# A change to a kernel

A Trainium2 kernel in Tile. Each change is traced through the code before it is run; then its result is given, and at the end why.

## The inputs

From the reference program:

~~~python
D_MODEL = 1024
BATCH = 1
SEQ = 256
DEPTH = 2
N_MIXERS = 4
PLE_DIM = 256
ALPHA = (2 * DEPTH) ** 0.25
BETA = (8 * DEPTH) ** -0.25
LN_EPS = 1e-5
RMS_EPS = 1e-6
FOX_HEADS = 16
FOX_HEAD_DIM = D_MODEL // FOX_HEADS
Q_BLOCK = 128
LRU_WIDTH = 1280
LRU_BLOCKS = 10
LRU_BLOCK_DIM = LRU_WIDTH // LRU_BLOCKS
LRU_CONV = 4
LRU_C = 8.0
CONF_KERNEL = 31
GDN_HEADS = 8
GDN_HEAD_DIM = D_MODEL // GDN_HEADS
GDN_CONV = 4
GDN_CHUNK = 64
D_FF = 2816
N_EXPERTS = 8
TOP_K = 2
D_EXPERT = 3584
MOE_BLOCK = 256
N_FOX = len(range(0, DEPTH, N_MIXERS))
N_LRU = len(range(1, DEPTH, N_MIXERS))
N_CONV = len(range(2, DEPTH, N_MIXERS))
N_GDN = len(range(3, DEPTH, N_MIXERS))
N_DENSE = len(range(0, DEPTH, 2))
N_MOE = len(range(1, DEPTH, 2))
kernel_name = "hybrid_fox_rglru_conformer_gdn_moe_trunk"
~~~

The reference program's inputs, by name, type and shape:

~~~text
x: float32 [1, 256, 1024]
p: float32 [2, 1, 256, 256]
ln_mix_g: float32 [2, 1024]
ln_mix_b: float32 [2, 1024]
ln_ffn_g: float32 [2, 1024]
ln_ffn_b: float32 [2, 1024]
ple_w: float32 [2, 256, 1024]
ple_gate_w: float32 [2, 1024, 1024]
fox_w_in: float32 [1, 1024, 3088]
fox_b_f: float32 [1, 16]
fox_w_out: float32 [1, 1024, 1024]
lru_w_in: float32 [1, 1024, 2560]
lru_conv_w: float32 [1, 4, 1280]
lru_conv_b: float32 [1, 1280]
lru_w_a: float32 [1, 10, 128, 128]
lru_b_a: float32 [1, 1280]
lru_w_x: float32 [1, 10, 128, 128]
lru_b_x: float32 [1, 1280]
lru_lambda: float32 [1, 1280]
lru_w_out: float32 [1, 1280, 1024]
cv_w_in: float32 [0, 1024, 2048]
cv_b_in: float32 [0, 2048]
cv_dw_w: float32 [0, 31, 1024]
cv_dw_b: float32 [0, 1024]
cv_ln_g: float32 [0, 1024]
cv_ln_b: float32 [0, 1024]
cv_w_out: float32 [0, 1024, 1024]
cv_b_out: float32 [0, 1024]
gdn_w_in: float32 [0, 1024, 4112]
gdn_conv_w: float32 [0, 4, 3072]
gdn_a_log: float32 [0, 8]
gdn_dt_bias: float32 [0, 8]
gdn_norm_g: float32 [0, 128]
gdn_w_out: float32 [0, 1024, 1024]
ffn_w_gu: float32 [1, 1024, 5632]
ffn_w_down: float32 [1, 2816, 1024]
moe_w_router: float32 [1, 1024, 8]
moe_b_router: float32 [1, 8]
moe_w_gu: float32 [1, 8, 1024, 7168]
moe_w_down: float32 [1, 8, 3584, 1024]
~~~

## The kernel

This version passes the check below. Parts that the changes do not touch are left out, as marked.

~~~python
from contextlib import ExitStack
import concourse.bass as bass
import concourse.tile as tile
from concourse import mybir
from concourse._compat import with_exitstack
F32 = mybir.dt.float32
F32R = mybir.dt.float32r
BF16 = mybir.dt.bfloat16
I32 = mybir.dt.int32
U32 = mybir.dt.uint32
AF = mybir.ActivationFunctionType
ALU = mybir.AluOpType
AX = mybir.AxisListType
PSUM = bass.MemoryType.PSUM
P = 128
S = 256
NT = S // P
D = 1024
KD = D // P
ALPHA = 4 ** 0.25
LN_EPS = 1e-5
HEADS = 16
DH = 64
D_FF = 2816
PLE = 256
LRU_W = 1280
LRU_B = LRU_W // P
N_EXP = 8
D_EXP = 3584
NG = D_EXP // 512
CAP = 128
NEG = -1.0e30
N_RAW = 6
N_PIECE = 4
N_SLAB = 16
LATE_STEP = N_EXP * NG - 1
class Stream:
    def __init__(self, nc, pool, slab):
        self.nc, self.pool, self.slab = nc, pool, slab
        self.todo, self.raws, self.parts = [], [], []
        self.used = 0
        self.limit = None
        self.n_raw, self.n_slab, self.where = N_RAW, 0, []
    def add(self, src, lo=None, loads=1, split=True):
        self.todo.append((src, lo or self.nc.vector, loads, split))
    def room(self, n_raw, n_slab):
        self.n_raw, self.n_slab = n_raw, n_slab
        self.ahead()
    def lend(self, pool, tag):
        self._load_one("lent", pool.tile([P, 2048], F32, tag=tag, name=f"raw{len(self.raws)}", bufs=1))
    def _load_one(self, where="raw", tile_=None):
        i = len(self.raws)
        src, _, loads, _ = self.todo[i]
        m, n = src.shape[1:]
        half = m // 2
        if where == "slab":
            halves, loads = [self.slab([P, half, n]) for _ in range(2)], 2
        else:
            if tile_ is None:
                tile_ = self.pool.tile([P, 2048], F32, tag="raw", name=f"raw{i}", bufs=N_RAW)
# ... lines 61 to 69 left out
    def split_into(self, alloc, n):
        for _ in range(n):
            while len(self.raws) * 2 <= len(self.parts):
                self._load_one()
            self._split_one(alloc)
    def _split_one(self, alloc=None):
        nc, n = self.nc, len(self.parts)
        i, q = divmod(n, 2)
        src, lo_engine, _, split = self.todo[i]
# ... lines 79 to 81 left out
        half = src.shape[1] // 2
        shape = [P, half, src.shape[2]]
        if alloc is None:
            hi = self.pool.tile(shape, F32R, tag="whi", name=f"whi{n}", bufs=N_PIECE)
            lo = self.pool.tile(shape, F32R, tag="wlo", name=f"wlo{n}", bufs=N_PIECE)
# ... lines 87 to 94 left out
    def ahead(self):
        n = len(self.todo)
        while len(self.raws) < n:
            waiting = self.where[self.used + N_PIECE // 2:]
            if waiting.count("raw") < self.n_raw:
                self._load_one()
            elif waiting.count("slab") < self.n_slab:
                self._load_one("slab")
            else:
# ... lines 104 to 109 left out
    def take_raw(self):
        self.ahead()
        halves, self.raws[self.used] = self.raws[self.used], None
        self.used += 1
        return halves
    def take(self):
        self.ahead()
        i = 2 * self.used
        halves = self.parts[i], self.parts[i + 1]
        self.parts[i] = self.parts[i + 1] = None
        half = self.todo[self.used][0].shape[1] // 2
        self.used += 1
        def w(k):
            hi, lo = halves[k // half]
            return hi[:, k % half, :], lo[:, k % half, :]
        return w
@with_exitstack
def hybrid_trunk_kernel(ctx: ExitStack, tc: tile.TileContext, x, p, ln_mix_g, ln_mix_b, ln_ffn_g, ln_ffn_b,
# ... lines 128 to 131 left out
    V, A, T, G = nc.vector, nc.scalar, nc.tensor, nc.gpsimd
    consts = ctx.enter_context(tc.tile_pool(name="consts", bufs=1))
    keep = ctx.enter_context(tc.tile_pool(name="keep", bufs=1))
    wpool = ctx.enter_context(tc.tile_pool(name="wpool", bufs=1))
    ps = ctx.enter_context(tc.tile_pool(name="ps", bufs=1, space=PSUM))
    act = ctx.enter_context(tc.tile_pool(name="act", bufs=1))
    uid = [0]
    def nm(s):
        uid[0] += 1
        return f"{s}_{uid[0]}"
    def bank(tag):
        return ps.tile([P, 512], F32, tag=tag, name=nm(tag), bufs={"acc": 4, "mm": 2, "tr": 2}[tag])
    def slab(shape, dt=F32):
        return act.tile(shape, dt, tag="slab", name=nm("slab"), bufs=N_SLAB)
    def x_tile():
        return keep.tile([P, D], F32, tag="x", name=nm("x"), bufs=4)
    def aux(shape, dt=F32, tag="aux"):
        return keep.tile(shape, dt, tag=tag, name=nm(tag), bufs=1)
    HALF = [slice(0, 512), slice(512, 1024)]
    TOK = [slice(0, P), slice(P, 2 * P)]
    ws = Stream(nc, wpool, slab)
    def cols(w, c, n=256):
        return w[:, c:c + n].rearrange("(k p) n -> p k n", p=P)
    def rows(w, r):
        return w[r:r + 2 * P, :].rearrange("(k p) n -> p k n", p=P)
    def moe_cols(e, up, j, h):
        c = up * D_EXP + 512 * j
        return moe_w_gu[0, e][512 * h:512 * (h + 1), c:c + 512].rearrange("(k p) n -> p k n", p=P)
    def add_ple(i):
        ws.add(rows(ple_w[i], 0), split=False)
    def add_gate(i):
        for c in range(4):
            ws.add(cols(ple_gate_w[i], 256 * c), None if c > 1 else G)
    for g in range(2):
        for part in range(3):
            for c in range(2):
                ws.add(cols(fox_w_in[0], part * D + g * 512 + c * 256), loads=1 if g + part + c else 2)
    for c in range(4):
        ws.add(rows(fox_w_out[0], 256 * c))
    add_ple(0)
    NJ = D_FF // 256
    for j in range(NJ):
        ws.add(cols(ffn_w_gu[0], 256 * j), None if j else G)
        ws.add(cols(ffn_w_gu[0], D_FF + 256 * j))
        if 0 < j < NJ - 1:
# ... lines 177 to 184 left out
    for j in range(5):
        ws.add(rows(lru_w_out[0], 256 * j), None if j else G)
    LAST = N_EXP * NG
    def add_gu(s, up):
        if s < LAST:
            ws.add(moe_cols(s // NG, up, s % NG, 0), None if s + up else G)
            ws.add(moe_cols(s // NG, up, s % NG, 1), None if s + up else G)
    def add_down(s):
        if s:
            e, j = divmod(s - 1, NG)
            ws.add(rows(moe_w_down[0, e], 512 * j))
            ws.add(rows(moe_w_down[0, e], 512 * j + 256), loads=2 if s == LAST else 1)
    add_ple(1)
    for s in range(LAST + 1):
# ... lines 199 to 206 left out
    for tb in range(NT):
        t = x_tile()
        for n in range(2):
            nc.sync.dma_start(t[:, HALF[n]], x[0, TOK[tb], HALF[n]])
        xcur.append(t)
    wf_raw = consts.tile([P, KD, HEADS], F32, name="wf_raw")
    nc.sync.dma_start(wf_raw, fox_w_in[0][:, 3 * D:].rearrange("(k p) n -> p k n", p=P))
    bf = consts.tile([HEADS, 1], F32, name="bf")
    A.dma_start(bf, fox_b_f.rearrange("o h -> h o"))
    diff_i = consts.tile([P, P], I32, name="diff_i")
    G.iota(diff_i, pattern=[[1, P]], base=0, channel_multiplier=-1)
    ident = consts.tile([P, P], F32, name="ident")
    V.tensor_scalar(ident, diff_i, 0.0, None, op0=ALU.is_equal)
    ident_r = consts.tile([P, P], F32R, name="ident_r")
    V.tensor_scalar(ident_r, diff_i, 0.0, None, op0=ALU.is_equal)
    ident_b = consts.tile([P, P], BF16, name="ident_b")
    V.tensor_scalar(ident_b, diff_i, 0.0, None, op0=ALU.is_equal)
    fox = x_tile()
    triu_ones, fzT, cT, ncT = (fox[:, S * i:S * (i + 1)] for i in range(4))
    fzT, cT, ncT = fzT[0:HEADS, :], cT[0:HEADS, :], ncT[0:HEADS, :]
    V.memset(triu_ones, 1.0)
    V.tensor_scalar(triu_ones[:, 0:P], diff_i, 0.0, None, op0=ALU.is_ge)
    before = consts.tile([P, P], BF16, name="before")
    V.tensor_scalar(before, diff_i, 0.0, None, op0=ALU.is_gt)
    ones_b = consts.tile([P, P], BF16, name="ones_b")
    V.memset(ones_b, 1.0)
    maskc = consts.tile([P, P], BF16, name="maskc")
    V.tensor_scalar(maskc, diff_i, 0.0, NEG, op0=ALU.is_gt, op1=ALU.mult)
    slot_i = consts.tile([P, P], I32, name="slot_i")
    G.iota(slot_i, pattern=[[1, P]], base=0, channel_multiplier=0)
    slots = consts.tile([P, P], F32, name="slots")
    V.tensor_copy(slots, slot_i)
    slots1 = consts.tile([P, P], F32, name="slots1")
    V.tensor_scalar_add(slots1, slot_i, 1.0)
    nhalf = consts.tile([P, 1], F32, name="nhalf")
    G.memset(nhalf, -0.5)
    def splits_after(*ins):
        with ExitStack() as st:
            for i in ins:
                st.enter_context(tc.issue_after(i.ins))
            ws.limit = None
            ws.ahead()
    def transposed(get, tb, dst):
        b = bank("tr")
        for k in range(4):
            T.transpose(b[:, k * P:(k + 1) * P], get(k), ident)
        bv = b.rearrange("p (k t) -> p k t", k=4)
        hi, lo = dst
        return (A.copy(hi[:, :, TOK[tb]], bv),
                V.tensor_sub(lo[:, :, TOK[tb]], bv, hi[:, :, TOK[tb]].bitcast(F32)))
    def new_xT():
        return [(slab([P, 4, S], F32R), slab([P, 4, S], F32R)) for _ in range(2)]
    def x_transpose(xt, tb, dst, half=None):
        for h in range(2) if half is None else (half,):
            ins = transposed(lambda k: xt[:, h * 512 + k * P:h * 512 + (k + 1) * P], tb, dst[h])
        return ins
    def mm3(o, lh, ll, rh, rl, first, last):
        T.matmul(o, lh, rh, start=first, stop=False)
        T.matmul(o, lh, rl, start=False, stop=False)
        return T.matmul(o, ll, rh, start=False, stop=last)
    def tok_cols(o, xT, w, tb, k0=0, nk=KD, first=True, last=True):
        for k in range(nk):
            xh, xl = xT[(k0 + k) // 4]
            kk = (k0 + k) % 4
            mm3(o, xh[:, kk, TOK[tb]], xl[:, kk, TOK[tb]], *w(k), first and k == 0, last and k == nk - 1)
    def feat_cols(o, xT, w, c, k0=0, nk=KD, first=True, last=True):
        sl = slice(c * P, (c + 1) * P)
        for k in range(k0, k0 + nk):
            xh, xl = xT[k // 4]
            hi, lo = w(k)
            ins = mm3(o, hi[:, sl], lo[:, sl], xh[:, k % 4, :], xl[:, k % 4, :],
                      first and k == k0, last and k == k0 + nk - 1)
        return ins
    def row_chunks(accs, parts, tb, first, last, by_half=False):
        n_p = len(parts)
        order = [(q, n) for q in range(n_p) for n in range(2)]
        for q, n in sorted(order, key=lambda t: t[1]) if by_half else order:
            yh, yl, w = parts[q]
            for k in range(2):
                hi, lo = w(k)
                mm3(accs[n], yh[:, k, TOK[tb]], yl[:, k, TOK[tb]], hi[:, HALF[n]], lo[:, HALF[n]],
                    first and q == 0 and k == 0, last and q == n_p - 1 and k == 1)
    ln_gb = {}
    def load_ln(key, g, b, tiles=None):
        if tiles is None:
            t = aux([P, 2, D])
            tiles = t[:, 0, :], t[:, 1, :]
        for t, v in zip(tiles, (g, b)):
            nc.sync.dma_start(t, v.rearrange("(o d) -> o d", o=1).broadcast_to([P, D]))
        ln_gb[key] = tiles
    def norm_stats(t, n, st):
        V.bn_stats(st[:, n, :], t[:, HALF[n]])
    def norm_apply(t, st, key):
        g, b = ln_gb[key]
        mv = keep.tile([P, 2], F32, tag="lnmv", name=nm("lnmv"), bufs=2)
        V.bn_aggr(mv, st)
        rstd = keep.tile([P, 1], F32, tag="lnrs", name=nm("lnrs"), bufs=2)
        G.tensor_scalar_add(rstd, mv[:, 1:2], LN_EPS)
        ins = G.tensor_tensor(rstd, rstd, nhalf, op=ALU.pow)
        for ns in HALF:
            V.scalar_tensor_tensor(t[:, ns], t[:, ns], mv[:, 0:1], g[:, ns], op0=ALU.subtract, op1=ALU.mult)
        for ns in HALF:
            V.scalar_tensor_tensor(t[:, ns], t[:, ns], rstd, b[:, ns], op0=ALU.mult, op1=ALU.add)
        return ins
    def new_stats():
        return keep.tile([P, 2, 6], F32, tag="lnst", name=nm("lnst"), bufs=2)
    def residual_norm(accs, xt, key):
        t, st = x_tile(), new_stats()
        for n in range(2):
            V.scalar_tensor_tensor(t[:, HALF[n]], xt[:, HALF[n]], ALPHA, accs[n], op0=ALU.mult, op1=ALU.add)
            norm_stats(t, n, st)
        return t, norm_apply(t, st, key)
    def p_load(i):
        ts = []
        for tb in range(NT):
            t = keep.tile([P, PLE], F32, tag="praw", name=nm("praw"), bufs=2)
            nc.sync.dma_start(t, p[i, 0, TOK[tb], :])
            ts.append(t)
        return ts
    def p_transpose(ts):
        b = bank("tr")
        for tb in range(NT):
            for k in range(2):
                T.transpose(b[:, k * S + tb * P:k * S + (tb + 1) * P], ts[tb][:, k * P:(k + 1) * P], ident)
        t = keep.tile([P, 2, S], F32, tag="pT", name=nm("pT"), bufs=1)
        A.copy(t, b.rearrange("p (k t) -> p k t", k=2))
        return t
    def ple_proj(pT, new):
        w = ws.take_raw()
        r = []
        for tb in range(NT):
            r.append(new())
            for n in range(2):
                b = bank("mm")
                for k in range(2):
                    ins = T.matmul(b, pT[:, k, TOK[tb]], w[k][:, 0, HALF[n]], start=k == 0, stop=k == 1)
                A.copy(r[tb][:, HALF[n]], b)
                yield r, ins
    def ple_gate(xs, xT, ple, new_sg, done, short_end=False):
        for n in range(2):
            w0, w1 = ws.take(), ws.take()
            for tb in range(NT):
                sg = new_sg()
                c0 = 512 * n
                for ws_ in ((w0,), (w1,)) if short_end and n == tb == 1 else ((w0, w1),):
                    b = bank("mm")
                    c1 = c0 + 256 * len(ws_)
                    for i, w in enumerate(ws_):
                        tok_cols(b[:, 256 * i:256 * (i + 1)], xT, w, tb)
                    part = sg[:, c0 - 512 * n:c1 - 512 * n]
                    A.activation(part, b[:, 0:c1 - c0], AF.Sigmoid)
                    V.tensor_mul(part, part, ple[tb][:, c0:c1])
                    V.tensor_add(xs[tb][:, c0:c1], xs[tb][:, c0:c1], part)
                    done(tb, c0, c1)
                    c0 = c1
    def log1p_exp_neg(z, shape, name):
        def t_(s):
            return consts.tile(shape, F32, name=f"{name}_{s}")
        e, d, q, q2, s = t_("e"), t_("d"), t_("q"), t_("q2"), t_("s")
        V.scalar_tensor_tensor(e, z, -1.0, z, op0=ALU.mult, op1=ALU.min)
        A.activation(e, e, AF.Exp)
        V.tensor_scalar_add(d, e, 2.0)
        V.reciprocal(d, d)
        V.tensor_mul(q, e, d)
        V.tensor_mul(q2, q, q)
        V.tensor_scalar(s, q2, 2.0 / 15, 2.0 / 13, op0=ALU.mult, op1=ALU.add)
        for c in (11, 9, 7, 5, 3, 1):
            V.tensor_mul(s, s, q2)
            V.tensor_scalar_add(s, s, 2.0 / c)
        V.tensor_mul(s, s, q)
        return s
    xT = new_xT()
    ins0, ins = [x_transpose(xcur[tb], tb, xT) for tb in range(NT)]
    splits_after(*ins)
    wf_h = consts.tile([P, KD, HEADS], F32R, name="wf_h")
    wf_l = consts.tile([P, KD, HEADS], F32R, name="wf_l")
    with tc.issue_after(ins0[0].ins), tc.issue_after(ins0[1].ins):
        A.copy(wf_h, wf_raw)
        V.tensor_sub(wf_l, wf_raw, wf_h.bitcast(F32))
    fps = bank("tr")
    for k in range(KD):
        xh, xl = xT[k // 4]
        mm3(fps[:HEADS, 0:S], wf_h[:, k, :], wf_l[:, k, :], xh[:, k % 4, :], xl[:, k % 4, :], k == 0, k == KD - 1)
    V.tensor_scalar(fzT, fps[:HEADS, 0:S], bf, None, op0=ALU.add)
    att = ExitStack()
    ap = att.enter_context(tc.tile_pool(name="att", bufs=1))
    def log_forget():
        fz_ps = bank("tr")
        fzv = fz_ps[:, 0:NT * HEADS].rearrange("p (t h) -> p t h", t=NT)
        for tb in range(NT):
            T.transpose(fzv[:, tb, :], fzT[:, TOK[tb]], ident[:HEADS, :HEADS])
        fz = consts.tile([P, NT, HEADS], F32, name="fz")
        V.tensor_copy(fz, fzv)
        l1 = log1p_exp_neg(fz, [P, NT, HEADS], "lf")
        logf = consts.tile([P, NT, HEADS], F32, name="logf")
        V.scalar_tensor_tensor(logf, fz, 0.0, l1, op0=ALU.min, op1=ALU.subtract)
        return logf
    def cumulate(logf):
        cb = bank("tr")
        T.matmul(cb[:HEADS, 0:S], logf[:, 0, :], triu_ones, start=True, stop=False)
        T.matmul(cb[:HEADS, P:S], logf[:, 1, :], triu_ones[:, 0:P], start=False, stop=True)
        V.tensor_copy(cT, cb[:HEADS, 0:S])
        A.mul(ncT, cb[:HEADS, 0:S], -1.0)
    def in_proj(g):
        qk = {"q": [], "k": []}
        for which in "qk":
            for c in range(2):
                t = slab([P, 4, S])
                G.memset(t[64:128, :, :], 0.0)
                G.memset(t[64:66, :, :], 1.0)
                w = ws.take()
                tv = t.rearrange("p (t two) s -> p t two s", two=2)
                b = bank("mm")
                bv = b.rearrange("p (t s) -> p t s", t=2)
                for u in range(2):
                    ins = feat_cols(bv[:, u, :], xT, w, u)
                for two in range(2):
                    src_ps = bv[two * 64:(two + 1) * 64, :, :]
                    if which == "q":
                        A.mul(tv[0:64, :, two, :], src_ps, DH ** -0.5)
                    else:
                        V.tensor_copy(tv[0:64, :, two, :], src_ps)
                qk[which].append(t)
                if g == 0 and which + str(c) == "q1":
                    logf = log_forget()
                if g == 0 and which + str(c) == "k1":
                    with tc.issue_after(ins.ins):
                        cumulate(logf)
        for which, crow, src in (("q", 64, cT), ("k", 65, ncT)):
            for c in range(2):
                h0 = g * 8 + c * 4
                nc.sync.dma_start(qk[which][c][crow:crow + 1, :, :], src[h0:h0 + 4, :])
        vt = slab([P, NT, 512])
        w0, w1 = ws.take(), ws.take()
        for tb in range(NT):
            b = bank("mm")
            tok_cols(b[:, 0:256], xT, w0, tb)
            tok_cols(b[:, 256:512], xT, w1, tb)
            A.copy(vt[:, tb, :], b)
        return qk["q"], qk["k"], vt
    def attend(g, qs, ks, vt, oT):
        for tb in range(NT):
            nk = tb + 1
            hp = 4 // nk
            kw = nk * P
            nmx = ap.tile([P, 8], F32, tag="nmx", name=nm("nmx"), bufs=2)
            ssum = ap.tile([P, 8], F32, tag="ssum", name=nm("ssum"), bufs=2)
            obs = []
            for h0 in range(0, 8, hp):
                if h0 % 4 == 0:
                    obs.append(bank("acc"))
                b = bank("mm")
                bv = b.rearrange("p (h s) -> p h s", h=hp)
                for h in range(hp):
                    hh = h0 + h
                    T.matmul(bv[:, h, :], qs[hh // 4][:, hh % 4, TOK[tb]], ks[hh // 4][:, hh % 4, 0:kw],
                             start=True, stop=False)
                    T.matmul(bv[:, h, kw - P:], ident_b, maskc, start=False, stop=True)
                V.tensor_reduce(nmx[:, h0:h0 + hp], bv, axis=AX.X, op=ALU.max, negate=True)
                pr = ap.tile([P, hp, kw], F32, tag="pr", name=nm("pr"), bufs=3)
                for h in range(hp):
                    A.activation(pr[:, h, :], bv[:, h, :], AF.Exp, bias=nmx[:, h0 + h:h0 + h + 1],
                                 accum_out=ssum[:, h0 + h:h0 + h + 1])
                pb = bank("tr")
                pv = pb.rearrange("p (h k q) -> p h k q", h=hp, k=nk)
                for h in range(hp):
                    for k in range(nk):
                        T.transpose(pv[:, h, k, :], pr[:, h, k * P:(k + 1) * P], ident)
                prT = ap.tile([P, hp, nk, P], F32, tag="prT", name=nm("prT"), bufs=3)
                V.tensor_copy(prT, pv)
                for h in range(hp):
                    hh = h0 + h
                    for k in range(nk):
                        T.matmul(obs[-1][:, (hh % 4) * DH:(hh % 4 + 1) * DH], prT[:, h, k, :],
                                 vt[:, k, hh * DH:(hh + 1) * DH], start=k == 0, stop=k == nk - 1)
            rs = ap.tile([P, 8], F32, tag="rs", name=nm("rs"), bufs=2)
            V.reciprocal(rs, ssum)
            o = oy[:, 2 * g + tb, :]
            ov = o.rearrange("p (h d) -> p h d", d=DH)
            for q, ob in enumerate(obs):
                V.tensor_mul(ov[:, 4 * q:4 * q + 4, :], ob[:, 0:4 * DH].rearrange("p (h d) -> p h d", d=DH),
                             rs[:, 4 * q:4 * q + 4, None].to_broadcast([P, 4, DH]))
            transposed(lambda k: o[:, k * P:(k + 1) * P], tb, oT[g])
    oT = new_xT()
    oy = aux([P, 4, 512], tag="y")
    qkv = in_proj(0)
    p0 = p_load(0)
    load_ln("mix0", ln_mix_g[0], ln_mix_b[0])
    pT = p_transpose(p0)
    attend(0, *qkv, oT)
    chan = consts.tile([80, P], F32, name="chan")
    nc.sync.dma_start(chan[0:40, :], lru_conv_w[0].rearrange("k (c p) -> (k c) p", p=P))
    for n, v in enumerate((lru_conv_b, lru_b_a, lru_b_x, lru_lambda)):
        nc.sync.dma_start(chan[40 + 10 * n:50 + 10 * n, :], v[0].rearrange("(c p) -> c p", p=P))
    b = bank("tr")
    T.transpose(b[:, 0:80], chan, ident[0:80, 0:80])
    ch = consts.tile([P, 80], F32, name="ch")
    V.tensor_copy(ch, b[:, 0:80])
    lam = ch[:, 70:80]
    l1 = log1p_exp_neg(lam, [P, LRU_B], "sp")
    sp8 = consts.tile([P, LRU_B], F32, name="sp8")
    V.tensor_scalar(sp8, lam, -1.0, 0.0, op0=ALU.mult, op1=ALU.max)
    V.tensor_add(sp8, sp8, l1)
    V.tensor_scalar_mul(sp8, sp8, -8.0)
    qkv = in_proj(1)
    attend(1, *qkv, oT)
    att.close()
    def half_parts(yT, c, w):
        hi, lo = yT[c // 2]
        k = 2 * (c % 2)
        return hi[:, k:k + 2, :], lo[:, k:k + 2, :], w
    def accumulators():
        return [[bank("acc") for _ in range(2)] for _ in range(NT)]
    accs = accumulators()
    for c in range(2):
        part = half_parts(oT, c, ws.take())
        for tb in range(NT):
            row_chunks(accs[tb], [part], tb, c == 0, False)
    ws.limit = 2 * ws.used + 5
    parts = [half_parts(oT, c, ws.take()) for c in (2, 3)]
    xT = new_xT()
    x1 = []
    for tb in range(NT):
        row_chunks(accs[tb], parts, tb, False, True, tb == 1)
        t, ins = residual_norm(accs[tb], xcur[tb], "mix0")
        x1.append(t)
        x_transpose(x1[tb], tb, xT)
    splits_after(ins)
    for ple, _ in ple_proj(pT, lambda: slab([P, D])):
        pass
    load_ln("ffn0", ln_ffn_g[0], ln_ffn_b[0])
    wr_raw = consts.tile([P, KD, N_EXP], F32, name="wr_raw")
    nc.sync.dma_start(wr_raw, moe_w_router[0].rearrange("(k p) n -> p k n", p=P))
    br = consts.tile([N_EXP, 1], F32, name="br")
    nc.sync.dma_start(br, moe_b_router.rearrange("o e -> e o"))
    wax = []
    for c in range(0, LRU_B, 4):
        n = min(4, LRU_B - c)
        t = slab([P, 2, 4, P])
        for k, w in enumerate((lru_w_a, lru_w_x)):
            nc.sync.dma_start(t[:, k, 0:n, :], w[0][c:c + n].rearrange("n i j -> i n j"))
        wax.append(t)
    ff = ExitStack()
    fp = ff.enter_context(tc.tile_pool(name="ff", bufs=1))
    accs = accumulators()
    sy = aux([P, 4, 2, S], tag="y")
    def ff_up(j):
        wg, wu = ws.take(), ws.take()
        hh = fp.tile([P, 2, S], F32R, tag="hh", name=nm("hh"), bufs=3)
        hl = fp.tile([P, 2, S], F32R, tag="hl", name=nm("hl"), bufs=3)
        for c in range(2):
            b = bank("mm")
            feat_cols(b[:, 0:S], xT, wg, c)
            feat_cols(b[:, S:2 * S], xT, wu, c)
            sl = sy[:, j % 4, c, :]
            A.activation(sl, b[:, 0:S], AF.Silu)
            V.tensor_mul(sl, sl, b[:, S:2 * S])
            A.copy(hh[:, c, :], sl)
            V.tensor_sub(hl[:, c, :], sl, hh[:, c, :].bitcast(F32))
        return hh, hl
    def ff_up_by_block():
        wg, wu = ws.take(), ws.take()
        hh = fp.tile([P, 2, S], F32R, tag="hh", name=nm("hh"), bufs=3)
        hl = fp.tile([P, 2, S], F32R, tag="hl", name=nm("hl"), bufs=3)
        for tb in range(NT):
            b = bank("mm")
            tok_cols(b[:, 0:S], xT, wg, tb)
            tok_cols(b[:, S:2 * S], xT, wu, tb)
            sl = sy[:, 0, tb, :]
            A.activation(sl, b[:, 0:S], AF.Silu)
            V.tensor_mul(sl, sl, b[:, S:2 * S])
            bt = bank("tr")
            for c in range(2):
                T.transpose(bt[:, c * P:(c + 1) * P], sl[:, c * P:(c + 1) * P], ident)
            bv = bt[:, 0:S].rearrange("p (c t) -> p c t", c=2)
            A.copy(hh[:, :, TOK[tb]], bv)
            V.tensor_sub(hl[:, :, TOK[tb]], bv, hh[:, :, TOK[tb]].bitcast(F32))
        return hh, hl
    held = ff_up_by_block()
    for j in range(1, NJ):
        h_new = ff_up(j)
        if j < NJ - 1:
            part = (*held, ws.take())
            for tb in range(NT):
                row_chunks(accs[tb], [part], tb, j == 1, False)
            held = h_new
    parts = [(*held, ws.take()), (*h_new, ws.take())]
    ws.split_into(slab, 3)
    xT = new_xT()
    x2 = []
    for tb in range(NT):
        row_chunks(accs[tb], parts, tb, False, True, tb == 1)
        t, ins = residual_norm(accs[tb], x1[tb], "ffn0")
        x2.append(t)
        x_transpose(x2[tb], tb, xT)
    ff.close()
    load_ln("mix1", ln_mix_g[1], ln_mix_b[1])
    xT3 = new_xT()
    ple_gate(x2, xT, ple, lambda: slab([P, 512]), lambda tb, c0, _: x_transpose(x2[tb], tb, xT3, c0 // 512))
    xT = xT3
    pT = p_transpose(p_load(1))
    lru = ExitStack()
    lp = lru.enter_context(tc.tile_pool(name="lru", bufs=1))
    GRP = [range(0, 4), range(4, 8), range(8, 10)]
    def blocks():
        t = [slab([P, 4, S]) for _ in range(3)]
        return t, [t[c // 4][:, c % 4, :] for c in range(LRU_B)]
    ut, us = blocks()
# ... lines 615 to 617 left out
    def scans(q):
        n = len(GRP[q])
        V.tensor_mul(it[q][:, 0:n, :], it[q][:, 0:n, :], rt[q][:, 0:n, :])
        for c in GRP[q]:
            V.tensor_tensor_scan(rs_[c], us[c], is_[c], 0.0, op0=ALU.mult, op1=ALU.add)
    def gates(c):
        b = bank("tr")
        T.matmul(b[:, 0:S], wax[c // 4][:, 0, c % 4, :], us[c], start=True, stop=True)
        T.matmul(b[:, S:2 * S], wax[c // 4][:, 1, c % 4, :], us[c], start=True, stop=True)
        A.activation(rs_[c], b[:, 0:S], AF.Sigmoid, bias=ch[:, 50 + c:51 + c])
        sig.append(A.activation(is_[c], b[:, S:2 * S], AF.Sigmoid, bias=ch[:, 60 + c:61 + c]))
        G.tensor_mul(is_[c], is_[c], us[c])
        V.tensor_scalar_mul(rs_[c], rs_[c], sp8[:, c:c + 1])
    for j in range(5):
        w = ws.take()
        if j == 0:
            bv = [bank("acc")[:, 0:S] for _ in range(2)]
            for k0 in (0, 4):
                for t in range(2):
                    feat_cols(bv[t], xT, w, t, k0, 4, k0 == 0, k0 == 4)
        else:
            b = bank("mm")
            bv = [b[:, 0:S], b[:, S:2 * S]]
            for t in range(2):
                feat_cols(bv[t], xT, w, t)
        for t in range(2):
            c = 2 * j + t
            u = us[c]
            A.activation(u, bv[t], AF.Identity, bias=ch[:, 40 + c:41 + c], scale=ch[:, 30 + c:31 + c])
            for k in range(3):
                sh = 3 - k
                V.scalar_tensor_tensor(u[:, sh:], bv[t][:, 0:S - sh], ch[:, 10 * k + c:10 * k + c + 1], u[:, sh:],
                                       op0=ALU.mult, op1=ALU.add)
        for c in {2: (0, 1), 3: (2, 3), 4: (4, 5, 6, 7)}.get(j, ()):
            gates(c)
    gate_ps = []
    for j, tag in enumerate(("acc", "mm", "mm", "tr", "tr")):
        w = ws.take()
        b = bank(tag)
        for t in range(2):
# ... lines 658 to 662 left out
        if j in (1, 2):
            with tc.issue_after(sig[-1].ins):
                for q, grp in ((0, GRP[0]),) if j == 1 else ((1, GRP[1]), (2, GRP[2])):
                    n = len(grp)
                    u, m = ut[q][:, 0:n, :], rt[q][:, 0:n, :]
                    A.activation(u, m, AF.Exp)
                    sq = slab([P, 4, S])
                    sig.append(A.activation(sq[:, 0:n, :], m, AF.Tanh, scale=-1.0))
                    G.tensor_mul(m, u, u)
                    V.scalar_tensor_tensor(m, m, 1.0, sq[:, 0:n, :], op0=ALU.add, op1=ALU.mult)
        if j == 3:
            with tc.issue_after(sig[-1].ins):
                for q, grp in enumerate(GRP):
                    n = len(grp)
                    m = rt[q][:, 0:n, :]
                    sq_i = A.activation(m, m, AF.Sqrt)
            scans(0)
    ws.room(N_RAW - 2, 3)
    accs = accumulators()
    parts = []
    yy = aux([P, 2, 2, 2, S], F32R, tag="y")
    for j in range(5):
        yh, yl = yy[:, j % 2, 0, :, :], yy[:, j % 2, 1, :, :]
        ge = lp.tile([P, 2, S], F32, tag="ge", name=nm("ge"), bufs=2)
        gv = gate_ps[j].rearrange("p (t s) -> p t s", t=2)
        with tc.issue_after(sq_i.ins):
            A.activation(ge, gv, AF.Gelu_apprx_tanh)
        for t in range(2):
            V.tensor_mul(ge[:, t, :], ge[:, t, :], rs_[2 * j + t])
        A.copy(yh, ge)
        V.tensor_sub(yl, ge, yh.bitcast(F32))
        if j < 2:
            scans(j + 1)
        if j == 2:
            ws.room(N_RAW - 2, 6)
        if j == 3:
            ws.limit = 2 * ws.used + 5
        parts.append((yh, yl, ws.take()))
        if j < 3:
            for tb in range(NT):
                row_chunks(accs[tb], parts, tb, j == 0, False)
            parts = []
    lru.close()
    mp = ctx.enter_context(tc.tile_pool(name="moe", bufs=1))
    def persist(shape, dt, name):
        return consts.tile(shape, dt, name=name)
# ... lines 709 to 714 left out
    def route_logits(tb):
        x3T = aux([P, KD, P], tag="y") if tb else keep.tile([P, KD, P], F32, tag="x", name=nm("x3T"), bufs=4)
        for h in range(2):
            b = bank("tr")
            for k in range(4):
                t_i = T.transpose(b[:, k * P:(k + 1) * P], x3[tb][:, h * 512 + k * P:h * 512 + (k + 1) * P], ident)
            bv = b.rearrange("p (k t) -> p k t", k=4)
            evac.append((V.tensor_copy if h else A.copy)(x3T[:, 4 * h:4 * h + 4, :], bv))
        lgT_ps = bank("tr")
        for k in range(KD):
            T.matmul(lgT_ps[0:N_EXP, 0:P], wr_raw[:, k, :], x3T[:, k, :], start=k == 0, stop=k == KD - 1)
        lgT = consts.tile([N_EXP, P], F32, tag="lgT", name=nm("lgT"), bufs=2)
        V.tensor_scalar(lgT, lgT_ps[0:N_EXP, 0:P], br, None, op0=ALU.add)
        lg_ps = bank("tr")
        return lg_ps, t_i, T.transpose(lg_ps[:, 0:N_EXP], lgT, ident[0:N_EXP, 0:N_EXP])
    def route(tb, lg_ps):
        def small(s, w=N_EXP, dt=F32):
            return consts.tile([P, w], dt, tag=s, name=nm(s), bufs=2)
        lg = small("lg")
        V.tensor_copy(lg, lg_ps[:, 0:N_EXP])
        mx, ix, ixf = small("mx"), small("ix", dt=U32), small("ixf")
        V.max(mx, lg)
        V.max_index(ix, mx, lg)
        V.tensor_copy(ixf, ix)
# ... lines 739 to 744 left out
        if tb:
            T.matmul(o, ones_b, sel[:, 0, :], start=True, stop=False)
        T.matmul(o, before, sel[:, tb, :], start=tb == 0, stop=True)
        V.scalar_tensor_tensor(posm[:, tb, :], o, 1.0, self32[:, tb, :], op0=ALU.add, op1=ALU.mult)
        def weights():
            w1, w2 = small("w1", 1), small("w2", 1)
            V.tensor_sub(w2, mx[:, 1:2], mx[:, 0:1])
            A.activation(w2, w2, AF.Exp)
            V.tensor_scalar_add(w1, w2, 1.0)
            V.reciprocal(w1, w1)
            V.tensor_mul(w2, w2, w1)
            V.tensor_scalar_mul(s1, s1, w1)
            V.scalar_tensor_tensor(wt[:, tb, :], s2, w2, s1, op0=ALU.mult, op1=ALU.add)
        return weights
    pos_ps = bank("mm")
    wts, lgs, evac = [], [], []
    for tb in range(NT):
        row_chunks(accs[tb], parts, tb, False, True, tb == 1)
        t, ins = residual_norm(accs[tb], x2[tb], "mix1")
        x3.append(t)
        if tb:
            splits_after(ins)
            steps = ple_proj(pT, x_tile)
            for _ in range(3):
                ple, last = next(steps)
            with tc.issue_after(last.ins):
                lgs.append(route_logits(1))
            with tc.issue_after(lgs[1][1].ins):
                wts.append(route(0, lgs[0][0]))
            with tc.issue_after(lgs[1][2].ins):
                next(steps)
            wts.append(route(1, lgs[1][0]))
        else:
            lgs.append(route_logits(0))
    ws.lend(keep, "aux")
    ws.lend(keep, "y")
    def split_x3(after=()):
        r = []
        for tb in range(NT):
            t = [slab([P, D], F32R) for _ in range(2)]
            with ExitStack() as st:
                for i in after if tb else ():
                    st.enter_context(tc.issue_after(i.ins))
                A.copy(t[0], x3[tb])
                (V if tb else G).tensor_sub(t[1], x3[tb], t[0].bitcast(F32))
            r.append(t)
        return r
    x3s = split_x3(evac[2:])
    def one_hots():
        t = mp.tile([P, NT, 2 * CAP], F32R, tag="sl", name=nm("oh"), bufs=2)
        return [t[:, tb, :] for tb in range(NT)]
    def gather(e0):
        oh = one_hots()
        for tb, t in enumerate(oh):
# ... lines 799 to 801 left out
        xe = [wpool.tile([P, 2, KD, CAP], F32R, tag="raw", name=nm("xe"), bufs=N_RAW) for _ in range(2)]
# ... lines 803 to 812 left out
        for e in range(2):
# ... lines 814 to 817 left out
            t = mp.tile([P, S], F32R, tag="ohT", name=nm("ohT"), bufs=4)
# ... lines 819 to 821 left out
    def moe_gu_half(o, xe, k0):
        w = ws.take()
        for k in range(4):
            mm3(o, xe[:, 0, k0 + k, :], xe[:, 1, k0 + k, :], *w(k), k0 + k == 0, k0 + k == KD - 1)
    def moe_up(xe, sl):
        ub = bank("mm")
        moe_gu_half(ub, xe, 0)
        moe_gu_half(ub, xe, 4)
        V.tensor_mul(sl, sl, ub)
        return sl
    def moe_h_transpose(h, last=False):
# ... lines 833 to 838 left out
        else:
            hT = mp.tile([P, 4, P], F32R, tag="hT", name=nm("hT"), bufs=1)
            hTl = mp.tile([P, 4, P], F32R, tag="hTl", name=nm("hTl"), bufs=1)
        bv = b.rearrange("p (k t) -> p k t", k=4)
# ... lines 843 to 845 left out
    def moe_down(y, hT, hTl, j):
        ch_ = [ws.take()]
        for c in range(2):
            for k in range(2):
                hi, lo = ch_[c](k)
                for n in range(2):
                    mm3(y[n], hT[:, 2 * c + k, :], hTl[:, 2 * c + k, :], hi[:, HALF[n]], lo[:, HALF[n]],
                        j == 0 and c == 0 and k == 0, j == NG - 1 and c == 1 and k == 1)
            if c == 0:
                ch_.append(ws.take())
    def moe_split(y):
        r = []
        yy = aux([P, 2, 2, 512], F32R, tag="y")
        for n in range(2):
            yh, yl = yy[:, n, 0, :], yy[:, n, 1, :]
            A.copy(yh, y[n])
            V.tensor_sub(yl, y[n], yh.bitcast(F32))
            r.append((yh, yl))
        return r
    def moe_combine(e, tb, ohT, ys):
        for n, (yh, yl) in enumerate(ys):
            b = bank("acc")
            T.matmul(b, ohT[:, TOK[tb]], yl, start=True, stop=False)
            T.matmul(b, ohT[:, TOK[tb]], yh, start=False, stop=True)
            V.scalar_tensor_tensor(acc[tb][:, HALF[n]], b, wt[:, tb, e:e + 1], acc[tb][:, HALF[n]],
                                   op0=ALU.mult, op1=ALU.add)
    def late_expert(lt, big, e):
        xe, y, w0, w1, h, hT, oh = big
        for tb in range(NT):
            pz = lt.tile([P, 1], F32, tag="pz", name=nm("pz"), bufs=2)
# ... lines 876 to 906 left out
        for tb in range(NT):
# ... lines 908 to 915 left out
    def value(c):
        return nc.values_load(cnt[0:1, c:c + 1], min_val=0, max_val=S,
                              skip_runtime_bounds_check_because="an expert gets at most all tokens")
    def late_experts():
        big = [x_tile() for _ in range(2)]
        ty = aux([P, 4, 512], tag="y")
        big += [ty[:, i, :] for i in range(4)]
        big.append([t[:, 0:CAP] for t in one_hots()])
        with tc.tile_pool(name="late", bufs=1) as lt:
            with tc.If(value(N_EXP) > CAP):
                for e in range(N_EXP):
                    with tc.If(value(e) > CAP):
                        late_expert(lt, big, e)
# ... lines 929 to 934 left out
    for tb in range(NT):
# ... lines 936 to 939 left out
    for s in range(LAST + 1):
# ... lines 941 to 964 left out
        if s < LAST:
            moe_gu_half(gb, xe, 4)
            sl = mp.tile([P, 512], F32, tag="sl", name=nm("sl"), bufs=2)
# ... lines 968 to 982 left out
    for tb in range(NT):
# ... lines 984 to 987 left out
        ins = norm_apply(acc[tb], st, "ffn1")
# ... lines 989 to 991 left out
    def store(tb, c0, c1):
        nc.sync.dma_start(out[0, TOK[tb], c0:c1], acc[tb][:, c0:c1])
    ple_gate(acc, xT, ple, lambda: mp.tile([P, 512], F32, tag="sl", name=nm("sg"), bufs=2), store, True)
_INS = ["x", "p", "ln_mix_g", "ln_mix_b", "ln_ffn_g", "ln_ffn_b", "ple_w", "ple_gate_w", "fox_w_in", "fox_b_f",
# ... lines 996 to 998 left out
_OUTS = [((1, S, D), "float32")]
def kernel(**inputs):
# ... lines 1001 to 1007 left out
    for name in _INS:
        a = _np.ascontiguousarray(inputs[name])
        arrays[f"in_{name}_dram"] = a
        args.append(nc.dram_tensor(f"in_{name}_dram", a.shape, _mybir.dt.from_np(a.dtype), kind="ExternalInput").ap())
    for i, (shape, dtype) in enumerate(_OUTS):
        dt = _mybir.dt.from_np(_np.dtype(dtype))
        args.append(nc.dram_tensor(f"out_{i}_dram", shape, dt, kind="ExternalOutput").ap())
# ... lines 1015 to 1020 left out
~~~

## The check

Each version is built for the chip and then run in the instruction-level simulator with its race detector on. The run must end, and the outputs must be finite and agree with the reference within bounds. A version can fail by a data race, a semaphore race, a deadlock, NaN or inf, wrong values, a read of memory that it has not written, or a refusal by the build. The simulator fills memory that was never written with NaN and refuses most reads of bytes that still belong to an earlier tile. Tile gives a tile its slot at its first write; tiles of one tag take their slots in the order in which the code first writes them, while other ready work may be reordered; a deadlock over slots is found when the kernel is built.

## Change 1, to the kernel above

~~~diff
--- before.py
+++ after.py
@@ -407,93 +407,122 @@
         T.matmul(cb[:HEADS, P:S], logf[:, 1, :], triu_ones[:, 0:P], start=False, stop=True)
         V.tensor_copy(cT, cb[:HEADS, 0:S])
         A.mul(ncT, cb[:HEADS, 0:S], -1.0)
-    def in_proj(g):
-        qk = {"q": [], "k": []}
-        for which in "qk":
+    def in_proj(g, tag, qkv):
+        q, k, v = qkv
+        for which, ts in (("q", q), ("k", k)):
             for c in range(2):
                 t = slab([P, 4, S])
                 G.memset(t[64:128, :, :], 0.0)
                 G.memset(t[64:66, :, :], 1.0)
                 w = ws.take()
                 tv = t.rearrange("p (t two) s -> p t two s", two=2)
-                b = bank("mm")
+                b = bank(tag)
                 bv = b.rearrange("p (t s) -> p t s", t=2)
                 for u in range(2):
                     ins = feat_cols(bv[:, u, :], xT, w, u)
+                    if u == 0:
+                        yield ins
                 for two in range(2):
                     src_ps = bv[two * 64:(two + 1) * 64, :, :]
                     if which == "q":
                         A.mul(tv[0:64, :, two, :], src_ps, DH ** -0.5)
                     else:
                         V.tensor_copy(tv[0:64, :, two, :], src_ps)
-                qk[which].append(t)
+                ts.append(t)
                 if g == 0 and which + str(c) == "q1":
                     logf = log_forget()
                 if g == 0 and which + str(c) == "k1":
                     with tc.issue_after(ins.ins):
                         cumulate(logf)
-        for which, crow, src in (("q", 64, cT), ("k", 65, ncT)):
-            for c in range(2):
-                h0 = g * 8 + c * 4
-                nc.sync.dma_start(qk[which][c][crow:crow + 1, :, :], src[h0:h0 + 4, :])
+                if g:
+                    crow, src = (64, cT) if which == "q" else (65, ncT)
+                    h0 = g * 8 + c * 4
+                    nc.sync.dma_start(t[crow:crow + 1, :, :], src[h0:h0 + 4, :])
+                yield ins
+        if g == 0:
+            for ts, crow, src in ((q, 64, cT), (k, 65, ncT)):
+                for c in range(2):
+                    nc.sync.dma_start(ts[c][crow:crow + 1, :, :], src[4 * c:4 * c + 4, :])
         vt = slab([P, NT, 512])
+        v.append(vt)
         w0, w1 = ws.take(), ws.take()
         for tb in range(NT):
-            b = bank("mm")
+            b = bank(tag)
             tok_cols(b[:, 0:256], xT, w0, tb)
             tok_cols(b[:, 256:512], xT, w1, tb)
-            A.copy(vt[:, tb, :], b)
-        return qk["q"], qk["k"], vt
-    def attend(g, qs, ks, vt, oT):
-        for tb in range(NT):
+            yield A.copy(vt[:, tb, :], b)
+    def attend(g, qkv):
+        qs, ks, (vt,) = qkv
+        groups = [(tb, h0, 4 // (tb + 1)) for tb in range(NT) for h0 in range(0, 8, 4 // (tb + 1))]
+        n_g = len(groups)
+        nmx, ssum, obs, pr, prT = {}, {}, {}, {}, {}
+        def scores(i):
+            tb, h0, hp = groups[i]
+            kw = (tb + 1) * P
+            if h0 == 0:
+                nmx[tb] = ap.tile([P, 8], F32, tag="nmx", name=nm("nmx"), bufs=2)
+                ssum[tb] = ap.tile([P, 8], F32, tag="ssum", name=nm("ssum"), bufs=2)
+            b = bank("mm")
+            bv = b.rearrange("p (h s) -> p h s", h=hp)
+            for h in range(hp):
+                hh = h0 + h
+                T.matmul(bv[:, h, :], qs[hh // 4][:, hh % 4, TOK[tb]], ks[hh // 4][:, hh % 4, 0:kw],
+                         start=True, stop=False)
+                T.matmul(bv[:, h, kw - P:], ident_b, maskc, start=False, stop=True)
+            V.tensor_reduce(nmx[tb][:, h0:h0 + hp], bv, axis=AX.X, op=ALU.max, negate=True)
+            pr[i] = ap.tile([P, hp, kw], F32, tag="pr", name=nm("pr"), bufs=3)
+            for h in range(hp):
+                A.activation(pr[i][:, h, :], bv[:, h, :], AF.Exp, bias=nmx[tb][:, h0 + h:h0 + h + 1],
+                             accum_out=ssum[tb][:, h0 + h:h0 + h + 1])
+        def transposes(i):
+            tb, h0, hp = groups[i]
             nk = tb + 1
-            hp = 4 // nk
-            kw = nk * P
-            nmx = ap.tile([P, 8], F32, tag="nmx", name=nm("nmx"), bufs=2)
-            ssum = ap.tile([P, 8], F32, tag="ssum", name=nm("ssum"), bufs=2)
-            obs = []
-            for h0 in range(0, 8, hp):
-                if h0 % 4 == 0:
-                    obs.append(bank("acc"))
-                b = bank("mm")
-                bv = b.rearrange("p (h s) -> p h s", h=hp)
-                for h in range(hp):
-                    hh = h0 + h
-                    T.matmul(bv[:, h, :], qs[hh // 4][:, hh % 4, TOK[tb]], ks[hh // 4][:, hh % 4, 0:kw],
-                             start=True, stop=False)
-                    T.matmul(bv[:, h, kw - P:], ident_b, maskc, start=False, stop=True)
-                V.tensor_reduce(nmx[:, h0:h0 + hp], bv, axis=AX.X, op=ALU.max, negate=True)
-                pr = ap.tile([P, hp, kw], F32, tag="pr", name=nm("pr"), bufs=3)
-                for h in range(hp):
-                    A.activation(pr[:, h, :], bv[:, h, :], AF.Exp, bias=nmx[:, h0 + h:h0 + h + 1],
-                                 accum_out=ssum[:, h0 + h:h0 + h + 1])
-                pb = bank("tr")
-                pv = pb.rearrange("p (h k q) -> p h k q", h=hp, k=nk)
-                for h in range(hp):
-                    for k in range(nk):
-                        T.transpose(pv[:, h, k, :], pr[:, h, k * P:(k + 1) * P], ident)
-                prT = ap.tile([P, hp, nk, P], F32, tag="prT", name=nm("prT"), bufs=3)
-                V.tensor_copy(prT, pv)
-                for h in range(hp):
-                    hh = h0 + h
-                    for k in range(nk):
-                        T.matmul(obs[-1][:, (hh % 4) * DH:(hh % 4 + 1) * DH], prT[:, h, k, :],
-                                 vt[:, k, hh * DH:(hh + 1) * DH], start=k == 0, stop=k == nk - 1)
-            rs = ap.tile([P, 8], F32, tag="rs", name=nm("rs"), bufs=2)
-            V.reciprocal(rs, ssum)
-            o = oy[:, 2 * g + tb, :]
-            ov = o.rearrange("p (h d) -> p h d", d=DH)
-            for q, ob in enumerate(obs):
-                V.tensor_mul(ov[:, 4 * q:4 * q + 4, :], ob[:, 0:4 * DH].rearrange("p (h d) -> p h d", d=DH),
-                             rs[:, 4 * q:4 * q + 4, None].to_broadcast([P, 4, DH]))
-            transposed(lambda k: o[:, k * P:(k + 1) * P], tb, oT[g])
-    oT = new_xT()
+            pb = bank("tr")
+            pv = pb.rearrange("p (h k q) -> p h k q", h=hp, k=nk)
+            for h in range(hp):
+                for k in range(nk):
+                    T.transpose(pv[:, h, k, :], pr[i][:, h, k * P:(k + 1) * P], ident)
+            prT[i] = ap.tile([P, hp, nk, P], F32, tag="prT", name=nm("prT"), bufs=3)
+            V.tensor_copy(prT[i], pv)
+        def sums(i):
+            tb, h0, hp = groups[i]
+            nk = tb + 1
+            if h0 == 0:
+                obs[tb] = bank("acc")
+            for h in range(hp):
+                hh = h0 + h
+                for k in range(nk):
+                    T.matmul(obs[tb][:, hh * DH:(hh + 1) * DH], prT[i][:, h, k, :],
+                             vt[:, k, hh * DH:(hh + 1) * DH], start=k == 0, stop=k == nk - 1)
+            if h0 + hp == 8:
+                rs = ap.tile([P, 8], F32, tag="rs", name=nm("rs"), bufs=2)
+                V.reciprocal(rs, ssum[tb])
+                o = oy[:, 2 * g + tb, :]
+                V.tensor_mul(o.rearrange("p (h d) -> p h d", d=DH), obs[tb].rearrange("p (h d) -> p h d", d=DH),
+                             rs[:, :, None].to_broadcast([P, 8, DH]))
+                transposed(lambda k: o[:, k * P:(k + 1) * P], tb, oT[g])
+        for i in range(n_g + 2):
+            if i < n_g:
+                scores(i)
+            yield
+            if 1 <= i <= n_g:
+                transposes(i - 1)
+            if i >= 2:
+                sums(i - 2)
+    def weave(main, others):
+        for _ in main:
+            next(others, None)
+    oT = [(slab([P, 4, S], F32R), slab([P, 4, S], F32R))]
     oy = aux([P, 4, 512], tag="y")
-    qkv = in_proj(0)
+    qkv = [], [], []
+    for _ in in_proj(0, "mm", qkv):
+        pass
     p0 = p_load(0)
     load_ln("mix0", ln_mix_g[0], ln_mix_b[0])
     pT = p_transpose(p0)
-    attend(0, *qkv, oT)
+    qkv1 = [], [], []
+    proj1 = in_proj(1, "acc", qkv1)
+    weave(attend(0, qkv), proj1)
     chan = consts.tile([80, P], F32, name="chan")
     nc.sync.dma_start(chan[0:40, :], lru_conv_w[0].rearrange("k (c p) -> (k c) p", p=P))
     for n, v in enumerate((lru_conv_b, lru_b_a, lru_b_x, lru_lambda)):
@@ -508,20 +537,35 @@
     V.tensor_scalar(sp8, lam, -1.0, 0.0, op0=ALU.mult, op1=ALU.max)
     V.tensor_add(sp8, sp8, l1)
     V.tensor_scalar_mul(sp8, sp8, -8.0)
-    qkv = in_proj(1)
-    attend(1, *qkv, oT)
-    att.close()
+    for _ in proj1:
+        pass
+    oT.append((slab([P, 4, S], F32R), slab([P, 4, S], F32R)))
     def half_parts(yT, c, w):
         hi, lo = yT[c // 2]
         k = 2 * (c % 2)
         return hi[:, k:k + 2, :], lo[:, k:k + 2, :], w
     def accumulators():
         return [[bank("acc") for _ in range(2)] for _ in range(NT)]
-    accs = accumulators()
-    for c in range(2):
-        part = half_parts(oT, c, ws.take())
+    accs = []
+    def out_proj():
+        half = [half_parts(oT, c, ws.take()) for c in range(2)]
         for tb in range(NT):
-            row_chunks(accs[tb], [part], tb, c == 0, False)
+            accs.append([bank("acc") for _ in range(2)])
+            for c, (yh, yl, w) in enumerate(half):
+                for k in range(2):
+                    hi, lo = w(k)
+                    for n in range(2):
+                        mm3(accs[tb][n], yh[:, k, TOK[tb]], yl[:, k, TOK[tb]], hi[:, HALF[n]], lo[:, HALF[n]],
+                            c == k == 0, False)
+                    yield
+            if tb == 0:
+                for _ in range(8):
+                    yield
+    outp = out_proj()
+    weave(attend(1, qkv1), outp)
+    for _ in outp:
+        pass
+    att.close()
     ws.limit = 2 * ws.used + 5
     parts = [half_parts(oT, c, ws.take()) for c in (2, 3)]
     xT = new_xT()
~~~

### Trace

**Step 1. Hunks in order.**
- `in_proj(g, tag, qkv)` becomes a generator. It fills the caller's lists, takes its bank from `tag`, yields between the two `u` matmul chains, and for `g == 1` sends each `crow` DMA as soon as its `t` is built.
- `attend(g, qkv)` becomes a generator with stages `scores`, `transposes` and `sums`. `obs[tb]` is now one "acc" bank for eight heads (before: one bank per four heads). Tags "mm", "tr", "pr", "prT", "nmx", "ssum" and "rs" keep their bufs.
- `weave` is new. `oT` starts with one pair of slabs. `in_proj(0, "mm", qkv)` is drained, then `attend(0)` is woven with `in_proj(1, "acc", qkv1)`.
- `proj1` is drained after the `chan` block, and the second `oT` pair is appended there.
- `out_proj` replaces the loop of `row_chunks` over `c` 0 and 1, holds two weights at once, and makes `accs` in two parts. `att.close()` moves after it.

**Step 2. Do the generators run to the right places?** `groups` for `tb` 0 has `hp` 4, so `h0` is 0 and 4. For `tb` 1 `hp` is 2, so `h0` is 0, 2, 4, 6. Then `n_g` is 6 and `range(n_g + 2)` gives 8 yields.
- `i=0`: `scores(0)`, then q0 with `u=0`.
- `i=1`: `scores(1)`, q0 with `u=1` and its copies, `transposes(0)`.
- `i=3`: `scores(3)`, the end of q1, `transposes(2)`, `sums(1)`.
- `i=7`: the end of k1, then `sums(5)`.

`proj1` yields twice for each of q0, q1, k0, k1, so exactly eight are used. `for _ in proj1: pass` then makes `vt`. All six groups are scored (0..5), transposed (`i-1` = 0..5) and summed (`i-2` = 0..5). A body starts only at its first `next`, so `qs, ks, (vt,) = qkv` meets filled lists: `in_proj(0)` was drained before `attend(0)`, and `proj1` before `attend(1)`.

**Step 3. Do the weights come out in the right order?** The queue was filled per `g` with parts q, k, v and `c` 0, 1, then four `fox_w_out` rows. The takes in program order are 6 for g=0, q0 q1 k0 k1 v0 v1 for g=1, then two in `out_proj`, then `c in (2, 3)`. The draining of `proj1` precedes `outp`, so the sequence holds. `ws.limit = 2 * ws.used + 5` is set at the same `used` as before.

**Step 4. Slab slots: is 16 enough?** First writes up to the end of `proj1`: `xT` 4, qkv0 5, qkv1 5, `oT[0]` 2, in all 16, equal to `N_SLAB`. `n_slab` starts at 0, so the stream loads none here. `oT[1]` makes 18 and must wait, but its first write is in `sums(1)` of `attend(1)`, after every read of qkv0 by `attend(0)`. The later `new_xT()` can take the old `xT` slots, whose last readers are the `vt` matmuls. No cycle arises.

**Step 5. "acc" banks during `attend(0)`.** Four slots. First writes: q0 (`i=0`), q1 (`i=2`), obs0 (`i=2`, in `sums(0)`), k0 (`i=4`), obs1 (`i=4`, in `sums(2)`), k1 (`i=6`), then the two `vt` banks. obs1 is fifth and needs one release. q0's bank is released by the two `A.mul` copies after its `u=1` chain, which depend only on `xT`, the weight and the memset slab. None of these waits for obs1. k1 can use q1's or obs0's slot, both read earlier. This ring closes.

**Step 6. "acc" banks during `attend(1)`.** `out_proj` writes `accs[0]`, two banks, at `i=0`, with four `(c, k)` passes at `i` 0..3. Then eight yields follow, of which `i` 4..7 use four. obs0 comes at `i=2` and obs1 at `i=4`: four live. `accs[1]` comes only after the weave, in `for _ in outp`. Its two banks wait for the `V.tensor_mul` that reads obs0 and obs1, at `sums(1)` and `sums(5)`. Does that read need `accs[1]`? It needs `prT`, `vt` and `ssum` only. Without the eight yields `accs[1]` would be first-written at `i=4`, ahead of obs1; with them it is not.

**Step 7. Do the two held weights stop the queue?** `out_proj` holds c0 and c1 until the `tb` 1 passes, four halves, and `N_PIECE` is 4. The second `take()` calls `ahead()`, which may put a split of the third weight on `nc.vector`, to be written only once c0 is released. c0's last matmul needs `accs[1]`, which needs the vector's `tensor_mul` for obs. Would the split sit in front of it? Its destination has no slot until c0's last reader is placed, and other ready work may go ahead of it. The attention's vector work writes no tile of tags "whi" or "wlo", so it does not queue behind that split. `ahead` and `_split_one` are partly left out. The printed lines give no cycle.

**Step 8. Accumulation bits.** The Trainium skill's PSUM page says that `first_mm` clears the bits of the whole 2 KiB bank on the written quadrants, so two groups open at once in one bank and quadrant cannot both start with it. In `obs[tb]`, eight heads take 64 columns each, 512 in all. Per head the order is `start=k == 0` through `stop=k == nk - 1`, closed before the next head starts. A later start clears bits but not data, and finished heads receive no further matmul. In the projection banks `u=0` completes its 24 matmuls before `u=1` starts. Matmuls woven between them go to "mm", "tr" or another "acc" bank.

In `out_proj`, `c == k == 0` means both are zero, so each `n` bank starts once. Later, `row_chunks(accs[tb], parts, tb, False, True, ...)` continues without a start. Between them no start goes to these banks, since they stay live.

**Step 9. Other rings.** "pr" holds `i-1` and `i`, two of 3. "prT" holds two of 3. "nmx" and "ssum" have two tiles per call and bufs=2, and `attend(1)` first writes its own after `attend(0)`'s last `reciprocal` in program order. "mm" is used by `scores` alone in the weave; "tr" by `pb` and `transposed`, each evacuated by the next copies.

**Step 10. Values and operands.** For `g=1` the DMA reads `src[h0:h0 + 4]` with `h0` = 8 + 4c, rows 8..15 of `cT` or `ncT`, written in `cumulate` during `in_proj(0)`. Row 64 of q and row 65 of k get them over the memset ones; `scores` reads these after the drain in program order. For `g=0`, `src[4 * c:4 * c + 4]` equals the old `h0`, after `cumulate`. The new `tensor_mul` has one PSUM input, `obs[tb]` as [P, 8, 64], with `rs` broadcast from SBUF, which VectorE may take. All eight columns of `ssum` are written by the `accum_out` slices before `reciprocal`. `out_proj` reads `oT[0]` only (`c // 2` is 0), whose two `TOK` halves were written at `sums(1)` and `sums(5)` of `attend(0)`.

**Step 11. Pool lifetime.** `att.close()` follows both attends and `outp`; no later printed line uses `ap`. The rebound `accs = accumulators()` comes after `out_proj` is exhausted, so its closure is not misled.

**Step 12. Weighing.** No fault follows from the printed lines. The riskiest new access is `accs[1]`'s first write with four "acc" banks live; `for _ in range(8): yield` closes it by placing that write after both obs banks are read. The remaining doubt is the piece ring of step 7, whose lines are partly left out. The forecast is that the version passes.

Verdict before the run: it passes the check (chance of passing: 85 in 100).

### Result

The version passed the check.

## Why change 1 passed

A near version deadlocked:

~~~text
DeadlockException: Deadlock detected!
Tile aux_142_1589 (needed by I-1590, InstDMACopy from kernel.py::295) is waiting for a slot of tag 'aux' of pool 'keep' (bufs=1); all of that tag's slots are held by aux_31_618.
Tile acc_100_1325 (needed by I-1326, InstMatmult from kernel.py::495) is waiting for a slot of tag 'acc' of pool 'ps' (bufs=4); all of that tag's slots are held by acc_86_1245, acc_87_1246, acc_96_1304, acc_97_1305.
Tile whi34_1563 (needed by I-1565, InstTensorCopy from kernel.py::90) is waiting for a slot of tag 'whi' of pool 'wpool' (bufs=4); all of that tag's slots are held by whi28_1237, whi29_1241, whi30_1441, whi31_1445.
[cut]
~~~

From that version to this one:

~~~diff
--- before.py
+++ after.py
@@ -552,7 +552,14 @@
         for tb in range(NT):
             accs.append([bank("acc") for _ in range(2)])
-            for c in range(2):
-                row_chunks(accs[tb], [half[c]], tb, c == 0, False)
-                yield
+            for c, (yh, yl, w) in enumerate(half):
+                for k in range(2):
+                    hi, lo = w(k)
+                    for n in range(2):
+                        mm3(accs[tb][n], yh[:, k, TOK[tb]], yl[:, k, TOK[tb]], hi[:, HALF[n]], lo[:, HALF[n]],
+                            c == k == 0, False)
+                    yield
+            if tb == 0:
+                for _ in range(8):
+                    yield
     outp = out_proj()
     weave(attend(1, qkv1), outp)
~~~

The place most likely to break is the "acc" tag: four banks, shared by `accs[0]` (two), `accs[1]` (two) and the two `obs[tb]` banks. `weave` runs `next(others, None)` after `scores(i)` and before `sums(i - 2)`.

In the near version `out_proj` yielded once per `c`, so its third resumption, at `i=2`, first-wrote both `accs[1]` banks just before `sums(0)` first-wrote `obs[0]`. The message fits: `acc_100_1325` is needed by a matmul at line 495, which counts to the `T.matmul(obs[tb]` line of `sums`, while `acc_86`, `acc_87`, `acc_96` and `acc_97` hold all four slots. By the order in which the names are drawn, the waiting tile is `obs[0]`, and the holders are `accs[0]` (86, 87) and `accs[1]` (96, 97). Those accumulators are released only after the second half of the projection, which reads `oT[1]`, which needs obs. The rule, that tiles of one tag are first written in code order, comes from the task's text.

Here the passes take `i` 0 to 3, and `for _ in range(8)` absorbs the four resumptions at `i` 4 to 7; its other four yields run in the drain. So `accs[1]` follows both obs banks in code, and their `V.tensor_mul` readers need nothing from `accs[1]`.

The "whi" and "aux" waits are likely downstream: `whi28` to `whi31` are the weights of `c in (2, 3)`.

On a chip. No chip run of this version is shown, and a pass in the simulator leaves that open.

The trace in hindsight. The forecast was right. Step 6 decided it: four "acc" banks live, with the eight yields moving `accs[1]` behind both obs banks. Its counterfactual, first write at `i=4` without those yields, holds for the finer passes; the near version wrote at `i=2`. That counterfactual at `i=4` is not run.



Step 7 rested partly on left-out lines of `ahead` and `_split_one`; the pass settles that no cycle arises from the piece slots in this version. The pass also settles, for the build, the exact fit of 16 slabs in step 4 and the "acc" ring in step 5.

To carry over. When a generator that allocates accumulator banks is woven with another that uses the same tag, list the first writes by resumption number and check that the banks held to the end do not take all of the tag's slots before a bank whose result they need is first written.
